# A change to a kernel

A Trainium2 kernel in Tile. Each change is traced through the code before it is run; then its result is given, and at the end why.

## The inputs

From the reference program:

~~~python
D_MODEL = 2048
BATCH = 1
SEQ = 256
DEPTH = 2
N_MEM = 256
NUM_MIXERS = 2
N_A = (DEPTH + 1) // 2
N_B = DEPTH // 2
MIX_WIDTH = (3 * D_MODEL) // 4
XA_HEADS = 4
XA_WIDTH = D_MODEL - MIX_WIDTH
XA_DIM = XA_WIDTH // XA_HEADS
HGRN_HEAD_DIM = 128
HGRN_HEADS = MIX_WIDTH // HGRN_HEAD_DIM
GLA_HEADS = 4
GLA_KEY_WIDTH = MIX_WIDTH // 2
GLA_DK = GLA_KEY_WIDTH // GLA_HEADS
GLA_DV = MIX_WIDTH // GLA_HEADS
GLA_GATE_RANK = 16
GLA_GATE_NORMALIZER = 16.0
CHUNK = 64
D_FF = ((8 * D_MODEL // 3 + 255) // 256) * 256
EPS = 1e-6
HGRN_IN = 4 * MIX_WIDTH + XA_WIDTH
GLA_IN = 2 * GLA_KEY_WIDTH + 2 * MIX_WIDTH + GLA_GATE_RANK + XA_WIDTH
kernel_name = "hgrn2_gla_interleaved_memxattn_trunk"
_drawn_inputs = setup_inputs
def setup_inputs(seed: int = 0) -> dict:
    key = jax.random.key(seed)
    ks = jax.random.split(key, 20)
    f32 = jnp.float32
    def nrm(k, shape, scale):
        return jax.random.normal(k, shape, f32) * scale
    def gain(k, shape):
        return 1.0 + 0.02 * jax.random.normal(k, shape, f32)
    return {
        "x": jax.random.normal(ks[0], (BATCH, SEQ, D_MODEL), f32),
        "mem": jax.random.normal(ks[1], (BATCH, N_MEM, D_MODEL), f32),
        "norm_mix": gain(ks[2], (DEPTH, D_MODEL)),
        "norm_ffn": gain(ks[3], (DEPTH, D_MODEL)),
        "norm_mem": gain(ks[4], (D_MODEL,)),
        "norm_final": gain(ks[5], (D_MODEL,)),
        "hgrn_w_in": nrm(ks[6], (N_A, D_MODEL, HGRN_IN), D_MODEL ** -0.5),
        "hgrn_lb_logits": nrm(ks[7], (N_A, MIX_WIDTH), 0.5),
        "hgrn_onorm": gain(ks[8], (N_A, HGRN_HEAD_DIM)),
        "gla_w_in": nrm(ks[9], (N_B, D_MODEL, GLA_IN), D_MODEL ** -0.5),
        "gla_w_gk": nrm(ks[10], (N_B, GLA_GATE_RANK, GLA_KEY_WIDTH), GLA_GATE_RANK ** -0.5),
        "gla_b_gk": nrm(ks[11], (N_B, GLA_KEY_WIDTH), 0.01),
        "gla_onorm": gain(ks[12], (N_B, GLA_DV)),
        "w_mem_kv": nrm(ks[13], (DEPTH, D_MODEL, 2 * XA_WIDTH), D_MODEL ** -0.5),
        "w_out": nrm(ks[14], (DEPTH, D_MODEL, D_MODEL), D_MODEL ** -0.5),
        "w_gate_up": nrm(ks[15], (DEPTH, D_MODEL, 2 * D_FF), D_MODEL ** -0.5),
        "w_down": nrm(ks[16], (DEPTH, D_FF, D_MODEL), D_FF ** -0.5),
    }
def setup_inputs(seed=0):
    import zlib
    import numpy as np
    out = dict(_drawn_inputs(seed))
    spreads = {}
    factors = {'norm_ffn': 2.727,
     'norm_mem': 8.0,
     'norm_final': 7.528,
     'hgrn_onorm': 4.132,
     'gla_b_gk': 25.355,
     'gla_onorm': 40.937}
    for name, (base, spread) in spreads.items():
        noise = np.random.default_rng([zlib.crc32(name.encode()), seed]).standard_normal(out[name].shape)
        drawn = base * np.exp(spread * noise) if base else spread * noise
        out[name] = __import__('jax').numpy.asarray(drawn.astype(out[name].dtype))
    for name, factor in factors.items():
        out[name] = (out[name] * factor).astype(out[name].dtype)
    return out
~~~

## The kernel

This version passes the check below. Parts that the changes do not touch are left out, as marked.

~~~python
from contextlib import ExitStack
import numpy as np
import concourse.bass as bass
import concourse.tile as tile
from concourse import mybir
from concourse._compat import with_exitstack
F32 = mybir.dt.float32
F32R = mybir.dt.float32r
BF16 = mybir.dt.bfloat16
U8 = mybir.dt.uint8
AF = mybir.ActivationFunctionType
ALU = mybir.AluOpType
AX = mybir.AxisListType
P = 128
T = 256
NT = T // P
D = 2048
KT = D // P
NQ = KT // 4
MIX = 1536
XA = 512
XH = 4
DFF = 5632
GR = 16
DK = 192
DV = 384
EPS = 1e-6
LEVELS = (1, 2, 4, 8, 16, 32, 64)
@with_exitstack
def trunk_kernel(ctx: ExitStack, tc: tile.TileContext, x, mem, norm_mix, norm_ffn, norm_mem,
                 norm_final, hgrn_w_in, hgrn_lb_logits, hgrn_onorm, gla_w_in, gla_w_gk,
                 gla_b_gk, gla_onorm, w_mem_kv, w_out, w_gate_up, w_down, c_ident, c_mask, out):
    nc = tc.nc
    const = ctx.enter_context(tc.tile_pool(name="const", bufs=1))
    wts = ctx.enter_context(tc.tile_pool(name="wts", bufs=1))
    away = ctx.enter_context(tc.tile_pool(name="away", bufs=1, space=bass.MemoryType.DRAM))
    opp = ctx.enter_context(tc.tile_pool(name="opp", bufs=8))
    work = ctx.enter_context(tc.tile_pool(name="work", bufs=1))
    small = ctx.enter_context(tc.tile_pool(name="small", bufs=4))
    psum = ctx.enter_context(tc.tile_pool(name="psum", bufs=8, space=bass.MemoryType.PSUM))
    def bank(name):
        return psum.tile([P, 512], F32, tag="bank", name=name)
    mm_ps = aux_ps = bank
    ident = const.tile([P, P], F32, name="ident")
    nc.scalar.dma_start(out=ident, in_=c_ident)
    mem_v = mem[0].rearrange("(t p) d -> p t d", p=P)
    mtok = []
    for q, tg in enumerate(("F", "K", "Q", "sc")):
        mtok.append(work.tile([P, NT, 512], F32, tag=tg, name=f"mtok{q}"))
    def load_mem(q):
        nc.sync.dma_start(out=mtok[q], in_=mem_v[:, :, q * 512:(q + 1) * 512])
    load_mem(0)
    mrow = work.tile([P, P], F32, tag="T", name="mrow")
    nc.gpsimd.memset(mrow, 0.0)
    nc.sync.dma_start(out=mrow[0:KT, :], in_=norm_mem.rearrange("(k p) -> k p", p=P))
    prow = work.tile([P, P], F32, tag="scx", name="prow")
    nc.gpsimd.memset(prow, 0.0)
    h = const.tile([P, NT, D], F32, name="h")
    mask = const.tile([P, len(LEVELS) + 1, 64], U8, name="mask")
    mhalf = const.tile([P, 32], F32, name="mhalf")
    nc.vector.memset(mhalf, -0.5)
    gm = const.tile([P, KT], F32, name="gm")
    pm = aux_ps("pm")
    nc.tensor.transpose(out=pm[:, 0:P], in_=mrow, identity=ident)
    nc.vector.tensor_copy(gm, pm[:, 0:KT])
    pv = const.tile([P, P], F32, name="pv")
    g_mix = [pv[:, 0:16], pv[:, 16:32]]
    g_ffn = [pv[:, 32:48], pv[:, 48:64]]
    g_mem = gm
    g_ho = pv[:, 76:77]
    b_gk = [pv[:, 77:81], pv[:, 81:85]]
    g_go = pv[:, 85:88]
    lbt = const.tile([P, 4, 12], F32, name="lbt")
    lb = lbt[:, 2, :]
    oml = lbt[:, 3, :]
    def load_x(i):
        x_v = x[0].rearrange("(t p) d -> p t d", p=P)
        nc.sync.dma_start(out=h[:, :, i * 512:(i + 1) * 512], in_=x_v[:, :, i * 512:(i + 1) * 512])
    def load_params():
        rows = (
            (0, norm_mix.rearrange("l (k p) -> (l k) p", p=P)),
            (32, norm_ffn.rearrange("l (k p) -> (l k) p", p=P)),
            (64, hgrn_lb_logits[0].rearrange("(k p) -> k p", p=P)),
            (76, hgrn_onorm),
            (85, gla_onorm[0].rearrange("(k p) -> k p", p=P)),
        )
        for r0, src in rows:
            nc.sync.dma_start(out=prow[r0:r0 + src.shape[0], :], in_=src)
        bgk = gla_b_gk[0].rearrange("(h c) -> h c", c=DK)
        nc.sync.dma_start(out=prow[77:81, :], in_=bgk[:, 0:P])
        nc.sync.dma_start(out=prow[81:85, 0:DK - P], in_=bgk[:, P:DK])
        maskf = work.tile([P, len(LEVELS) + 1, 64], F32, tag="Q", name="maskf")
        nc.sync.dma_start(out=maskf, in_=c_mask)
        pp = aux_ps("pp")
        nc.tensor.transpose(out=pp[:, 0:P], in_=prow, identity=ident)
        nc.vector.tensor_copy(pv, pp[:, 0:P])
        nc.gpsimd.tensor_copy(mask, maskf)
        lg = pv[:, 64:76]
        nc.vector.tensor_tensor(out=lbt[:, 0, :], in0=lg, in1=lg, op=ALU.subtract)
        nc.scalar.activation(out=lbt[:, 1, :], in_=lbt[:, 0, :], func=AF.Exp)
        nc.vector.reciprocal(out=lbt[:, 2, :], in_=lbt[:, 1, :])
        nc.vector.tensor_tensor(out=lbt[:, 1, :], in0=lbt[:, 1, :], in1=lbt[:, 2, :], op=ALU.mult)
        nc.vector.tensor_tensor(out=lb, in0=lbt[:, 1, :], in1=lbt[:, 1, :], op=ALU.subtract)
        nc.vector.tensor_scalar(out=oml, in0=lb, scalar1=-1.0, scalar2=1.0, op0=ALU.mult, op1=ALU.add)
    class Engine:
        kept = False
        def __init__(self, engine):
            self.engine = engine
        def __getattr__(self, name):
            func = getattr(self.engine, name)
            def issue(*args, **kwargs):
                ins = func(*args, **kwargs)
                if Engine.kept:
                    tc.keep_in_program_order(ins)
                return ins
            return issue
    pe, ve, ac = Engine(nc.tensor), Engine(nc.vector), Engine(nc.scalar)
    waiting = []
    def due(key, work):
        waiting.append((key, len(waiting), work))
        waiting.sort(key=lambda w: w[0])
    def mark(key):
        while waiting and waiting[0][0] <= key:
            waiting.pop(0)[2]()
    def rstd(ss, n, dim, name):
        v = small.tile([P, 8], F32, tag="rv", name=f"{name}_v")
        r = small.tile([P, 8], F32, tag="rr", name=f"{name}_r")
        ve.tensor_scalar(out=v[:, 0:n], in0=ss, scalar1=1.0 / dim, scalar2=EPS, op0=ALU.mult, op1=ALU.add)
        nc.gpsimd.tensor_tensor(out=r[:, 0:n], in0=v[:, 0:n], in1=mhalf[:, 0:n], op=ALU.pow)
        return r
    def square_sum(src, acc, name):
        junk = work.tile([P, 512], BF16, tag="junk", name=f"junk_{name}")
        ac.activation(out=junk[:, 0:src.shape[1]], in_=src, func=AF.Square, accum_out=acc)
    class Quad:
        def __init__(self, tag, name):
            self.h = opp.tile([P, 4, T], F32R, tag=tag, name=f"{name}h")
            self.l = opp.tile([P, 4, T], F32R, tag=tag, name=f"{name}l")
        def x(self, k, t):
            return self.h[:, k, t * P:(t + 1) * P], self.l[:, k, t * P:(t + 1) * P]
        def put(self, k, n, ps, gain=None):
            ho = self.h[:, k:k + n, :].rearrange("p k t -> p (k t)")
            lo = self.l[:, k:k + n, :].rearrange("p k t -> p (k t)")
            if gain is None:
                ac.activation(out=ho, in_=ps, func=AF.Copy)
                ve.tensor_tensor(out=lo, in0=ps, in1=ho.bitcast(F32), op=ALU.subtract)
            else:
                ac.activation(out=ho, in_=ps, func=AF.Copy, scale=gain)
                ve.scalar_tensor_tensor(out=lo, in0=ps, scalar=gain, in1=ho.bitcast(F32),
                                               op0=ALU.mult, op1=ALU.subtract)
    def transposes(srcs, name):
        ps = aux_ps(name)
        turns(ps, [src(t) for src in srcs for t in range(NT)])
        return ps
    def turns(ps, srcs):
        for i, src in enumerate(srcs):
            pe.matmul(ps[:, i * P:(i + 1) * P], src, ident, start=i == 0, stop=i == len(srcs) - 1,
                             is_transpose=True, skip_group_check=True)
    def make_quad(quad, src, gains, same=False):
        for j in range(2):
            ps = transposes([lambda t, k=2 * j + i: src(k, t) for i in range(2)], f"tp_{quad.h.name}{j}")
            if gains is None or same:
                quad.put(2 * j, 2, ps, gains(0) if gains else None)
            else:
                for i in range(2):
                    quad.put(2 * j + i, 1, ps[:, i * T:(i + 1) * T], gains(2 * j + i))
        return quad
    pending = []
    def later(*pieces):
        pending.extend(pieces)
    def step():
        if pending:
            piece = pending.pop(0)
            if piece:
                piece()
    def flush():
        while pending:
            step()
    n_w = [0]
    def side(shape, name):
        return wts.tile(shape, F32, tag="parts", name=name, bufs=6)
    def new_raw():
        i = n_w[0]
        n_w[0] += 1
        return i, wts.tile([P, 4, 512], F32, tag="raw", name=f"raw{i}", bufs=3)
    def split(src, name, by=2):
        n, m = src.shape[1:]
        if n == 1:
            both = wts.tile([P, 2, 1, 512], F32R, tag="part", name=f"parts{name}", bufs=2)
        else:
            both = wts.tile([P, 2, 2, 512], F32R, tag="parts", name=f"parts{name}", bufs=6)
        for k in range(0, n, by):
            j = min(k + by, n)
            ac.copy(out=both[:, 0, k:j, 0:m], in_=src[:, k:j, :])
            ve.tensor_tensor(out=both[:, 1, k:j, 0:m], in0=src[:, k:j, :],
                                    in1=both[:, 0, k:j, 0:m].bitcast(F32), op=ALU.subtract)
        return [(both[:, 0, k, 0:m], both[:, 1, k, 0:m]) for k in range(n)]
    def weights(w, k0, nk, c0, n):
        i, raw = new_raw()
        m = 1 if i == 0 else nk
        for j in range(0, nk, m):
            nc.sync.dma_start(out=raw[:, j:j + m, 0:n],
                              in_=w[(k0 + j) * P:(k0 + j + m) * P, c0:c0 + n].rearrange("(k p) c -> p k c", p=P))
        return [p for k in range(0, nk, 2) for p in split(raw[:, k:k + 2, 0:n], f"{i}_{k}", 1 if i == 0 else 2)]
    def project(quads, order, w, c0, n, name, parts=None, prep=None, by_tile=None, onto=None, key=None):
        parts = parts or [(0, n)]
        ps = [[mm_ps(f"{name}_{i}_{t}") for t in range(NT)] for i in range(len(parts))]
        if by_tile is None:
            groups = [([qi], range(NT)) for qi in range(len(order))]
        else:
            groups = [(range(len(order)), [t]) for t in range(NT)]
        got = {}
        for qis, ts in groups:
            for qi in qis:
                q = order[qi]
                if prep:
                    prep(q)
                if qi not in got:
                    got[qi] = weights(w, 4 * q, 4, c0, n)
                    if key is not None:
                        mark(key + qi)
                    if onto and qi == 0:
                        for t in range(NT):
                            ac.copy(out=ps[0][t], in_=onto(t))
                for k, (hi, lo) in enumerate(got[qi]):
                    if key is None and (k == 2 or (k == 0 and qi > 0)):
                        step()
                    first = qi == 0 and k == 0 and not onto
                    last = qi == len(order) - 1 and k == 3
                    for t in ts:
                        xh, xl = quads[q].x(k, t)
                        for i, (o, m) in enumerate(parts):
                            acc = ps[i][t][:, 0:m]
                            free = dict(skip_group_check=True) if onto else {}
                            pe.matmul(acc, xh, hi[:, o:o + m], start=first, stop=False, **free)
                            pe.matmul(acc, xh, lo[:, o:o + m], start=False, stop=False, **free)
                            pe.matmul(acc, xl, hi[:, o:o + m], start=False, stop=last, **free)
            if by_tile is not None:
                by_tile(ts[0], ps[0][ts[0]])
        return ps if len(parts) > 1 else ps[0]
    PAIRS = "SSOSSOSB"
    HOMES = (("hq", "hq"),) * 4 + (("F", "K"), ("T", "sc"), ("Q", None), ("v", "gate"))
    FACTORS = {"S": ("x10", "x00", "x01", "x11", "s", "d0", "u", "z"), "O": ("x10", "x00", "x01", "x11", "d0", "d1"),
               "B": ("x10", "x00", "x01", "x11", "s", "d0", "u", "z", "d1")}
    class Forms:
        def __init__(self, p, name):
            self.kind = PAIRS[p]
            self.names = FACTORS[self.kind]
            n = len(self.names)
            th, tl = HOMES[p]
            if tl is None:
                both = work.tile([P, 2, n, P], F32R, tag=th, name=f"{name}hl")
                self.h, self.l = both[:, 0], both[:, 1]
            else:
                pool = opp if th == "hq" else work
                self.h = pool.tile([P, n, P], F32R, tag=th, name=f"{name}h")
                self.l = pool.tile([P, n, P], F32R, tag=tl, name=f"{name}l")
            self.name = name
        def get(self, name):
            i = self.names.index(name)
            return self.h[:, i, :], self.l[:, i, :]
        def put(self, ps, gains):
            g = work.tile([P, 8, P], F32, tag="stg", name=f"{self.name}g", bufs=2)
            for k in range(2):
                ac.activation(out=g[:, 2 * k:2 * k + 2, :], in_=ps[:, 2 * k * P:(2 * k + 2) * P].rearrange(
                    "p (a t) -> p a t", t=P), func=AF.Copy, scale=gains[k])
            tt = ve.tensor_tensor
            def parts(i, j, n):
                ac.copy(out=self.h[:, i:i + n, :], in_=g[:, j:j + n, :])
                tt(out=self.l[:, i:i + n, :], in0=g[:, j:j + n, :], in1=self.h[:, i:i + n, :].bitcast(F32), op=ALU.subtract)
            if self.kind == "O":
# ... lines 271 to 273 left out
            ve.scalar_tensor_tensor(out=g[:, 4, :], in0=g[:, 0, :], scalar=-1.0, in1=g[:, 3, :],
                                           op0=ALU.mult, op1=ALU.subtract)
            tt(out=g[:, 5, :], in0=g[:, 1, :], in1=g[:, 0, :], op=ALU.subtract)
            tt(out=g[:, 6, :], in0=g[:, 3, :], in1=g[:, 5, :], op=ALU.subtract)
# ... lines 278 to 282 left out
    TIMES = {"S": (1,) * 7, "O": (0, 2, 2, 2, 2, 0, 0), "H": (0, 2, 2, 2, 1, 0, 1)}
    def load_pair(raw, w, p, c0, c1, n):
        for j, c in ((slice(0, 4, 3), c0), (slice(1, 3), c1)):
            nc.sync.dma_start(out=raw[:, j, 0:n],
                              in_=w[2 * p * P:(2 * p + 2) * P, c:c + n].rearrange("(k p) c -> p k c", p=P))
    def seven(i, raw, between=None):
# ... lines 289 to 294 left out
        tt(out=raw[:, 0:2, :], in0=raw[:, 0:4:2, :], in1=raw[:, 1:2, :].broadcast_to([P, 2, n]), op=ALU.subtract)
        tt(out=raw[:, 2, :], in0=raw[:, 2, :], in1=raw[:, 0, :], op=ALU.add)
        tt(out=raw[:, 3, :], in0=raw[:, 3, :], in1=raw[:, 2, :], op=ALU.subtract)
        t5, t7 = split(raw[:, 0:2, :], f"{i}c")
        t6, t4 = split(raw[:, 2:4, :], f"{i}d")
        return {1: ("x00", b00), 2: ("x01", b10), 3: ("z", b11), 4: ("x11", t4), 5: ("s", t5), 6: ("u", t6), 7: ("d0", t7)}
    class Pair:
        MORE = ("s", "d0", "u", "z")
        def __init__(self, name, more):
            self.main = opp.tile([P, 2, 4, P], F32R, tag="hq", name=f"{name}x")
            self.more = opp.tile([P, 2, 4, P], F32R, tag="tq", name=f"{name}m") if more else None
            self.name = name
        def x(self, k, t):
            return self.main[:, 0, 2 * k + t, :], self.main[:, 1, 2 * k + t, :]
        def get(self, name):
            if name in self.MORE:
                i = self.MORE.index(name)
                return self.more[:, 0, i, :], self.more[:, 1, i, :]
            return self.x(int(name[2]), int(name[1]))
        def put(self, ps, gains):
            v = ps.rearrange("p (a t) -> p a t", t=P)
            if self.more is None:
                for k in range(2):
                    a = slice(2 * k, 2 * k + 2)
                    ac.activation(out=self.main[:, 0, a, :], in_=v[:, a, :], func=AF.Copy, scale=gains[k])
                    ve.scalar_tensor_tensor(out=self.main[:, 1, a, :], in0=v[:, a, :], scalar=gains[k],
                                                   in1=self.main[:, 0, a, :].bitcast(F32), op0=ALU.mult, op1=ALU.subtract)
                return
            g = work.tile([P, 8, P], F32, tag="stg", name=f"{self.name}g", bufs=2)
# ... lines 324 to 327 left out
            ve.scalar_tensor_tensor(out=g[:, 4, :], in0=g[:, 1, :], scalar=-1.0, in1=g[:, 3, :],
                                           op0=ALU.mult, op1=ALU.subtract)
            tt(out=g[:, 5, :], in0=g[:, 0, :], in1=g[:, 1, :], op=ALU.subtract)
            tt(out=g[:, 6, :], in0=g[:, 3, :], in1=g[:, 5, :], op=ALU.subtract)
            tt(out=g[:, 7, :], in0=g[:, 2, :], in1=g[:, 6, :], op=ALU.subtract)
            for part, j in ((self.main, 0), (self.more, 4)):
                ac.copy(out=part[:, 0], in_=g[:, j:j + 4, :])
                tt(out=part[:, 1], in0=g[:, j:j + 4, :], in1=part[:, 0].bitcast(F32), op=ALU.subtract)
    class Pairs:
        def __init__(self, a, b):
            self.pairs = a, b
        def x(self, k, t):
            return self.pairs[k // 2].x(k % 2, t)
    def project_two(pairs, plan, w, c0, c1, n, name, give, view=lambda ps: ps):
        ps, out = {}, []
        sevens, plains = iter(range(len(PAIRS))), iter(range(plan.count("S"), len(PAIRS)))
        left = {b: plan.count("S") * (b < 8) + 2 * plan.count("-") * (b in (2, 3, 4, 8)) for b in range(1, 9)}
        def product(b, left_factor, right):
            first = b not in ps
            if first:
                ps[b] = bank(f"{name}p{b}")
            left[b] -= 1
            (xh, xl), (hi, lo) = left_factor, right
            acc = ps[b][:, 0:n]
            pe.matmul(acc, xh, hi, start=first, stop=False)
            pe.matmul(acc, xh, lo, start=False, stop=False)
            pe.matmul(acc, xl, hi, start=False, stop=left[b] == 0)
        def add(to, b, other):
            ve.tensor_tensor(out=to, in0=view(ps[b][:, 0:n]), in1=other, op=ALU.add)
        def early():
            l, r = give()
            out.extend((l(0), l(1), r(0), r(1)))
            s0, s1, e1, e0 = out
            ac.copy(out=s0, in_=view(ps[1][:, 0:n]))
            add(e1, 6, s0)
            add(s1, 7, e1)
            add(e0, 5, s1)
            add(e1, 5, e1)
        for at, kind in enumerate(plan):
            i, raw = new_raw()
            if kind == "S":
# ... lines 369 to 372 left out
                for b in (1, 6, 7, 5, 2, 4, 3) if last else (3, 2, 1, 5, 7, 6, 4):
                    product(b, pairs[p].get(todo[b][0]), todo[b][1])
                if last and at == len(plan) - 1:
                    early()
                elif len(pending) > MANY:
# ... lines 378 to 382 left out
            b11, b10 = split(raw[:, 2:4, 0:n], f"{i}b")
            if at > 0 and at == plan.rindex("S") + 1:
                early()
            for k, (lf, rt) in enumerate(((b00, b01), (b10, b11))):
                step()
                for b, t, right_factor in ((2, 0, lf), (4, 1, lf), (8, 1, rt), (3, 0, rt)):
                    if b == 8 and len(pending) > MANY:
                        step()
                    product(b, pairs[p].x(k, t), right_factor)
        for to, b in zip(out, (2, 4, 3, 8)):
            add(to, b, to)
    def project_halves(forms, kinds, w, c0, c1, name, key, keep):
        left = {b: sum(TIMES[kind][b - 1] for kind in kinds) for b in range(1, 8)}
        ps = {}
        def product(b, left_factor, right):
            first = b not in ps
            if first:
                ps[b] = bank(f"{name}p{b}")
            left[b] -= 1
            (xh, xl), (hi, lo) = left_factor, right
            pe.matmul(ps[b], xh, hi, start=first, stop=False)
            pe.matmul(ps[b], xh, lo, start=False, stop=False)
            pe.matmul(ps[b], xl, hi, start=False, stop=left[b] == 0)
# ... lines 406 to 431 left out
    SEVEN = 3
    MANY = 12
    def h_quad(hq, q, gain, ss, name, queue=later, sevens=SEVEN):
        for t in range(NT):
            square_sum(h[:, t, q * 512:(q + 1) * 512], ss[:, t, q:q + 1], f"{name}{q}{t}")
        def turn():
            both = []
            for p in (2 * q, 2 * q + 1):
                both.append(Pair(f"{name}{p}", p < sevens))
                ps = transposes([lambda t, c=(2 * p + k) * P: h[:, t, c:c + P] for k in range(2)], f"tp_{name}{p}")
                both[-1].put(ps, [gain[:, 2 * p + k:2 * p + k + 1] for k in range(2)])
            hq[q] = Pairs(*both)
            hq.setdefault("pairs", {}).update({2 * q: both[0], 2 * q + 1: both[1]})
        queue(turn)
    def h_forms(forms, n, gain, ss, name):
        for t in range(NT):
            square_sum(h[:, t, n * 512:(n + 1) * 512], ss[:, t, n:n + 1], f"{name}{n}{t}")
        def turn(p):
            forms[p] = Forms(p, f"{name}{p}")
            ps = aux_ps(f"tp_{name}{p}")
            turns(ps, [h[:, t, (2 * p + k) * P:(2 * p + k + 1) * P] for t, k in ((1, 0), (0, 0), (0, 1), (1, 1))])
            forms[p].put(ps, [gain[:, 2 * p + k:2 * p + k + 1] for k in range(2)])
        later(lambda: turn(2 * n), lambda: turn(2 * n + 1))
    def h_scale(ss, name):
        red = small.tile([P, NT], F32, tag="hred", name=f"{name}_red")
        ve.reduce_sum(out=red, in_=ss, axis=AX.X)
        return rstd(red, NT, D, name)
    def new_ss(name):
        return small.tile([P, NT, NQ], F32, tag="hss", name=name)
    def add_h(ps, c0, n):
        for t in range(NT):
            hs = h[:, t, c0:c0 + n]
            ve.tensor_tensor(out=hs, in0=ps[t][:, 0:n], in1=hs, op=ALU.add)
    memq = []
    def prep_mem(q):
        if q > 0:
            load_mem(q)
        memq.append(make_quad(Quad("tq", f"mem{q}"), lambda k, t: mtok[q][:, t, k * P:(k + 1) * P],
                              lambda k: g_mem[:, 4 * q + k:4 * q + k + 1]))
    def mem_scale():
        mss = small.tile([P, NT, 4], F32, tag="mss", name="mss", bufs=1)
        for q in range(NQ):
            for t in range(NT):
                square_sum(mtok[q][:, t, :], mss[:, t, q:q + 1], f"m{q}{t}")
        mred = small.tile([P, NT], F32, tag="mred", name="mred", bufs=1)
        ve.reduce_sum(out=mred, in_=mss, axis=AX.X)
        return rstd(mred, NT, D, "rm")
    kT, vm = [], []
    for l in range(2):
        kv = side([P, 2, XH * T], f"kv{l}")
        kT.append(kv[:, 0, :].rearrange("p (h t) -> p h t", t=T))
        vm.append(kv[:, 1, :].rearrange("p (m c) -> p m c", c=XA))
        ps = project(memq, range(NQ), w_mem_kv[l], 0, XA, f"mk{l}", prep=prep_mem if l == 0 else None)
        if l == 0:
            rm = mem_scale()
        ks = work.tile([P, NT, XA], F32, tag="stg", name=f"ks{l}", bufs=2)
        for t in range(NT):
            ac.activation(out=ks[:, t, :], in_=ps[t], func=AF.Copy, scale=rm[:, t:t + 1])
        def turn_keys(l=l, ks=ks):
            for j in range(2):
                tp = transposes([lambda t, c=2 * j + i: ks[:, t, c * P:(c + 1) * P] for i in range(2)], f"tk{l}{j}")
                ve.tensor_copy(kT[l][:, 2 * j:2 * j + 2, :].rearrange("p h t -> p (h t)"), tp)
        later(turn_keys)
        ps = project(memq, range(NQ), w_mem_kv[l], XA, XA, f"mv{l}", prep=load_x if l == 0 else None)
        if l == 0:
            load_params()
            hq, ss, first_turns = {}, new_ss("ss_x"), []
            for q in range(NQ):
                h_quad(hq, q, g_mix[0], ss, "hx", later if q > 1 else first_turns.append)
        for t in range(NT):
            ac.activation(out=vm[l][:, t, :], in_=ps[t], func=AF.Copy, scale=rm[:, t:t + 1])
    kv_out = away.tile([P, 2, XH * T], F32, name="kv_out")
    later(lambda: nc.scalar.dma_start(out=kv_out, in_=kv))
    def attention(l, ps, r, yq):
        xs = work.tile([P, NT, XA], F32, tag="stg", name=f"xs{l}", bufs=2)
# ... lines 507 to 511 left out
        def turn_queries():
            st["xT"] = xT = work.tile([P, XH, T], F32, tag="Q", name=f"xT{l}")
            for j in range(2):
                tp = transposes([lambda t, c=2 * j + i: xs[:, t, c * P:(c + 1) * P] for i in range(2)], f"tx{l}{j}")
                ve.tensor_copy(xT[:, 2 * j:2 * j + 2, :].rearrange("p h t -> p (h t)"), tp)
        def softmax(t):
            xT = st["xT"]
            prob = st["prob", t] = work.tile([P, XH, T], F32, tag="FK"[t], name=f"prob{l}{t}")
            mx, nb, sm, rs = [small.tile([P, XH], F32, tag=tg, name=f"{tg}{l}{t}") for tg in ("mx", "nb", "sm", "rs")]
            for j in range(2):
                sp = aux_ps(f"as{l}{t}{j}")
                for i in range(2):
                    pe.matmul(sp[:, i * T:(i + 1) * T], xT[:, 2 * j + i, t * P:(t + 1) * P],
                                     kT[l][:, 2 * j + i, :], start=True, stop=True)
                ve.tensor_reduce(out=mx[:, 2 * j:2 * j + 2], in_=sp.rearrange("p (h m) -> p h m", h=2),
                                        axis=AX.X, op=ALU.max)
                ve.tensor_scalar(out=nb[:, 2 * j:2 * j + 2], in0=mx[:, 2 * j:2 * j + 2],
                                        scalar1=-scale, scalar2=None, op0=ALU.mult)
                for i in range(2):
                    c = 2 * j + i
# ... lines 532 to 534 left out
            for c in range(XH):
                ve.tensor_scalar(out=prob[:, c, :], in0=prob[:, c, :],
                                        scalar1=rs[:, c:c + 1], scalar2=None, op0=ALU.mult)
        def turn_probs(m):
            pT = st["pT", m] = work.tile([P, XH, T], F32, tag=("T", "sc")[m], name=f"pT{l}{m}")
            for j in range(2):
                tp = transposes([lambda t, c=2 * j + i: st["prob", t][:, c, m * P:(m + 1) * P] for i in range(2)],
                                f"ap{l}{m}{j}")
                ve.tensor_copy(pT[:, 2 * j:2 * j + 2, :].rearrange("p h t -> p (h t)"), tp)
        def mix():
            quad = yq[3] = Quad("tq", f"y{l}_3")
            for j in range(2):
                op = aux_ps(f"ao{l}{j}")
                for i in range(2):
                    c = 2 * j + i
                    for m in range(2):
                        pe.matmul(op[:, i * T:(i + 1) * T], vm[l][:, m, c * P:(c + 1) * P],
                                         st["pT", m][:, c, :], start=m == 0, stop=m == 1)
                quad.put(2 * j, 2, op)
        later(turn_queries, None, lambda: softmax(0), lambda: softmax(1), None,
              lambda: turn_probs(0), lambda: turn_probs(1), mix)
    def decays(st, F, name):
        n = F.shape[1]
        tots = work.tile([P, n * T], F32, tag="T", name=f"T{name}")
        st["T"] = {1: F.rearrange("p n t -> p (n t)")}
        at = 0
        for m in LEVELS[:-1]:
            tv = st["T"][m].rearrange("p (b o) -> p b o", o=2)
            nb = n * T // (2 * m)
            st["T"][2 * m] = tots[:, at:at + nb]
            ve.tensor_tensor(out=st["T"][2 * m], in0=tv[:, :, 0], in1=tv[:, :, 1], op=ALU.mult)
            at += nb
    def put_queries(st, Q, n0, n, ps, scale):
        v = ps.rearrange("p (n c o) -> p n c o", n=n, o=2)
        qv = Q[:, 0, n0:n0 + n, :].rearrange("p n (c o) -> p n c o", o=2)
        t2 = st["T"][2].rearrange("p (n c) -> p n c", c=T // 2)[:, n0:n0 + n, :]
        ac.activation(out=qv[:, :, :, 0], in_=v[:, :, :, 0], func=AF.Copy, scale=scale)
        for i in range(n):
            ac.activation(out=Q[:, 1, n0 + i, :].rearrange("p (b o m) -> p b o m", o=2, m=2)[:, :, 1, :],
                                 in_=v[:, i, :, 1].rearrange("p (b m) -> p b m", m=2), func=AF.Copy, scale=scale)
        ve.scalar_tensor_tensor(out=qv[:, :, :, 1], in0=v[:, :, :, 1], scalar=scale, in1=t2,
                                       op0=ALU.mult, op1=ALU.mult)
    def gated_scores(st, heads, name):
        nh = len(heads)
        ng = NT * nh
        def place(at, cols, i, ps, m):
            rows, n = ps.shape[0], at.shape[1]
            nb = 64 // m
            ve.copy_predicated(
                out=at[0:rows].rearrange("p g (b o m) -> p g b o m", o=2, m=m)[:, :, :, cols, :],
                mask=mask[0:rows, i, :].rearrange("p (b m) -> p b m", m=m).unsqueeze(1).broadcast_to([rows, n, nb, m]),
                data=ps.rearrange("p g (b m) -> p g b m", m=m))
        def grow(m):
            Q, K = st["Q"], st["K"]
            nb = K.shape[1] * T // (2 * m)
            tv = st["T"][m].rearrange("p (b o) -> p b o", o=2)
            qv = Q[:, 0, :, :].rearrange("p n (b o m) -> p (n b) o m", o=2, m=m)[:, :, 1 if m > 1 else 0, :]
            kv = K.rearrange("p n (b o m) -> p (n b) o m", o=2, m=m)[:, :, 0, :]
            ve.tensor_tensor(out=qv, in0=qv, in1=tv[:, :, 0].unsqueeze(2).broadcast_to([P, nb, m]), op=ALU.mult)
            ve.tensor_tensor(out=kv, in0=kv, in1=tv[:, :, 1].unsqueeze(2).broadcast_to([P, nb, m]), op=ALU.mult)
        def score(ps, f, t, q, i, parts, n=P):
            pe.matmul(ps[0:n], st["K"][:, f, t * P:t * P + n], q, start=i == 0, stop=i == len(parts) - 1)
        def even_diagonal():
            sc = st["sc"] = work.tile([P, ng, P], F32, tag="sc", name=f"sc{name}")
            nc.gpsimd.memset(sc, 0.0)
            ps = aux_ps(f"sd{name}").rearrange("p (g c) -> p g c", c=64)
            for t in range(NT):
                for a, parts in enumerate(heads):
                    for i, f in enumerate(parts):
                        q = st["Q"][:, 0, f, t * P:(t + 1) * P].rearrange("p (c o) -> p c o", o=2)[:, :, 0]
                        score(ps[:, t * nh + a, :], f, t, q, i, parts)
            place(sc, 0, 0, ps[:, 0:ng, :], 1)
            grow(1)
        def pairs():
            sc = st["sc"]
            for t in range(NT):
                ps = aux_ps(f"sp{name}{t}").rearrange("p (g x c) -> p g x c", x=2, c=64)
                for a, parts in enumerate(heads):
                    for i, f in enumerate(parts):
                        q = st["Q"][:, :, f, t * P:(t + 1) * P].rearrange("p x (b o m) -> p x b o m", o=2, m=2)[:, :, :, 1, :]
                        score(ps[:, a, :, :].rearrange("p x (b m) -> p x b m", m=2), f, t, q, i, parts)
                place(sc[:, t * nh:(t + 1) * nh, :], 1, 1, ps[:, 0:nh, 1, :], 1)
                place(sc[:, t * nh:(t + 1) * nh, :], 1, 2, ps[:, 0:nh, 0, :], 2)
            grow(2)
        def level(li):
            m = LEVELS[li]
            keys = max(P - m, 96)
            ps = aux_ps(f"sl{name}{m}").rearrange("p (g c) -> p g c", c=64)
            for t in range(NT):
                for a, parts in enumerate(heads):
                    for i, f in enumerate(parts):
                        q = st["Q"][:, 0, f, t * P:(t + 1) * P].rearrange("p (b o m) -> p b o m", o=2, m=m)[:, :, 1, :]
                        score(ps[:, t * nh + a, :].rearrange("p (b m) -> p b m", m=m), f, t, q, i, parts, keys)
            place(st["sc"], 1, 1 + li, ps[0:keys, 0:ng, :], m)
            grow(m)
        def across():
            scx = st["scx"] = work.tile([P, nh, P], F32, tag="scx", name=f"scx{name}")
            px = aux_ps(f"px{name}")
            for a, parts in enumerate(heads):
                for i, f in enumerate(parts):
                    score(px[:, a * P:(a + 1) * P], f, 0, st["Q"][:, 0, f, P:T], i, parts)
            ac.copy(out=scx.rearrange("p a t -> p (a t)"), in_=px[:, 0:nh * P])
        return [even_diagonal, None, pairs, None, lambda: level(2), lambda: level(3), None, lambda: level(4),
                lambda: level(5), None, lambda: level(6), across]
    def readout(st, a, nh, t, v, ops):
        sc, scx = st["sc"], st["scx"]
        if t == 0:
            pe.matmul(ops, sc[:, a, :], v(0), start=True, stop=True)
        else:
            pe.matmul(ops, scx[:, a, :], v(0), start=True, stop=False)
            pe.matmul(ops, sc[:, nh + a, :], v(1), start=False, stop=True)
    def hgrn_group(w, g, hq, r, yq):
        st = {}
        def stages(plan, *what):
            dst = []
            def give():
                for c0, name, func in what:
                    tag, bufs = ("stg", 2) if name in "fq" else (name, 1)
                    dst.append(work.tile([P, NT, 512], F32, tag=tag, name=f"{name}s{g}", bufs=bufs))
                return [lambda t, d=d: d[:, t, :] for d in dst]
# ... lines 655 to 660 left out
        def turn_f():
            F = work.tile([P, 4, T], F32, tag="F", name=f"F{g}")
            K = st["K"] = work.tile([P, 4, T], F32, tag="K", name=f"K{g}")
            for j in range(2):
                tp = transposes([lambda t, c=2 * j + i: fs[:, t, c * P:(c + 1) * P] for i in range(2)], f"tf{g}{j}")
                for i in range(2):
                    c = 2 * j + i
                    ve.tensor_scalar(out=F[:, c, :], in0=tp[:, i * T:(i + 1) * T],
                                            scalar1=oml[:, 4 * g + c:4 * g + c + 1],
                                            scalar2=lb[:, 4 * g + c:4 * g + c + 1], op0=ALU.mult, op1=ALU.add)
            ve.tensor_scalar(out=K, in0=F, scalar1=-1.0, scalar2=1.0, op0=ALU.mult, op1=ALU.add)
            decays(st, F, f"h{g}")
        def turn_q():
            Q = st["Q"] = work.tile([P, 2, 4, T], F32, tag="Q", name=f"Q{g}")
            for j in range(2):
                tp = transposes([lambda t, c=2 * j + i: qs[:, t, c * P:(c + 1) * P] for i in range(2)], f"tq{g}{j}")
                put_queries(st, Q, 2 * j, 2, tp, 1.0)
        def read():
            for t in range(NT):
# ... lines 680 to 682 left out
                ss = small.tile([P, 4], F32, tag="oss", name=f"oss{g}{t}")
                for a in range(4):
                    square_sum(po[:, a * P:(a + 1) * P], ss[:, a:a + 1], f"o{g}{t}{a}")
                ro = rstd(ss, 4, P, f"ro{g}{t}")
                for a in range(4):
                    c = slice(a * P, (a + 1) * P)
                    ve.scalar_tensor_tensor(out=gate[:, t, c], in0=po[:, c], scalar=ro[:, a:a + 1],
                                                   in1=gate[:, t, c], op0=ALU.mult, op1=ALU.mult)
        def turn_y():
            yq[g] = make_quad(Quad("tq", f"y0_{g}"), lambda k, t: gate[:, t, k * P:(k + 1) * P], lambda k: g_ho, same=True)
        fs, qs = stages("----SSS-", (MIX, "f", AF.Sigmoid), (0, "q", AF.Silu))
        later(None, None, turn_f, turn_q, None, *gated_scores(st, [[0], [1], [2], [3]], f"h{g}"))
        v, gate = stages("----SSS-" if g < 2 else "----SS--", (2 * MIX, "v", AF.Copy), (3 * MIX, "gate", AF.Silu))
        later(*([None, None, read, None, turn_y] if g < 2 else [read, None, turn_y]))
    def hgrn(hq, r, yq):
        w = hgrn_w_in[0]
        later(*first_turns)
        ps = project(hq, (2, 3, 0, 1), w, 4 * MIX, XA, "hx")
        attention(0, [[(0, ps[t])] for t in range(NT)], r, yq)
        for g in range(3):
            hgrn_group(w, g, hq, r, yq)
    def gla_pair(w, pr, dec, decay, hq, r, yq):
        kw = MIX // 2
        st = {}
        def turn_k():
            decays(st, dec[pr], f"g{pr}")
            K = st["K"] = work.tile([P, 4, T], F32, tag="K", name=f"GK{pr}")
            for j in range(2):
                tp = transposes([lambda t, i=i: ks[:, t, j, i * P:(i + 1) * P] for i in range(2)], f"tgk{pr}{j}")
                ac.copy(out=K[:, 2 * j:2 * j + 2, :].rearrange("p h t -> p (h t)"), in_=tp)
        def turn_q():
            Q = st["Q"] = work.tile([P, 2, 4, T], F32, tag="Q", name=f"GQ{pr}")
            for j in range(2):
                tp = transposes([lambda t, i=i: qs[:, t, j, i * P:(i + 1) * P] for i in range(2)], f"tgq{pr}{j}")
                put_queries(st, Q, 2 * j, 2, tp, float(DK) ** -0.5)
        def read(a):
            hd = 2 * pr + a
            for t in range(NT):
                po = aux_ps(f"gpo{hd}{t}")
                readout(st, a, 2, t, lambda s: v[a][:, s, :], po[:, 0:DV])
                ss = small.tile([P, 4], F32, tag="oss", name=f"goss{hd}{t}")
                square_sum(po[:, 0:DV], ss[:, 0:1], f"go{hd}{t}")
                ro = rstd(ss[:, 0:1], 1, DV, f"gro{hd}{t}")
                ve.scalar_tensor_tensor(out=gate[a][:, t, :], in0=po[:, 0:DV], scalar=ro[:, 0:1],
                                               in1=gate[a][:, t, :], op0=ALU.mult, op1=ALU.mult)
        def turn_y(a):
            hd = 2 * pr + a
            for i in range(3):
                f = 3 * hd + i
                q, k = divmod(f, 4)
                if k == 0:
                    yq[q] = Quad("tq", f"y1_{q}")
                tp = transposes([lambda t: gate[a][:, t, i * P:(i + 1) * P]], f"ty1_{f}")
                yq[q].put(k, 1, tp[:, 0:T], g_go[:, i:i + 1])
        dst = []
        def give():
            for name in "kq":
                dst.append(work.tile([P, NT, 2, T], F32, tag="stg", name=f"gs{name}{pr}", bufs=2))
                nc.gpsimd.memset(dst[-1][:, :, :, DK:T], 0.0)
            return [lambda t, d=d: d[:, t, :, 0:DK] for d in dst]
        project_two(hq["pairs"], "------S-", w, kw + pr * 2 * DK, pr * 2 * DK, 2 * DK, f"gk{pr}", give,
# ... lines 744 to 753 left out
        for a in range(2):
            def give():
                for dst, tag in ((gate, "gate"), (v, "v")):
                    dst.append(work.tile([P, NT, DV], F32, tag=tag, name=f"g{tag}{pr}{a}"))
                return [lambda t, d=d[a]: d[:, t, :] for d in (gate, v)]
# ... lines 759 to 764 left out
    def gla(hq, r, yq):
# ... lines 766 to 772 left out
        wgk = gk[:, 0:4, :]
        nc.gpsimd.memset(wgk, 0.0)
        nc.sync.dma_start(out=wgk[0:GR, :, 0:DK], in_=gla_w_gk[0].rearrange("r (h c) -> r h c", c=DK))
        psx = [project(hq, range(NQ), w, 3 * MIX + i * half, half, f"gx{i}") for i in range(2)]
        low = gk[:, 4, :].rearrange("p (t c) -> p t c", c=P)
        nc.gpsimd.memset(low, 0.0)
        for t in range(NT):
            ac.activation(out=low[:, t, 0:GR], in_=psx[0][t][:, 0:GR], func=AF.Copy, scale=r[:, t:t + 1])
        lowT = gk[:, 5, :]
        dec = {}
        def turn_low():
            tp = transposes([lambda t: low[:, t, :]], "tlow")
            ve.tensor_copy(lowT, tp[:, 0:T])
        def decay(pr):
            F = dec[pr] = work.tile([P, 4, T], F32, tag="F", name=f"GF{pr}")
            ab = work.tile([P, 4, T], F32, tag="stg", name=f"ab{pr}", bufs=2)
            for a in range(2):
                hd = 2 * pr + a
                zp = aux_ps(f"zp{hd}")
                for j in range(2):
                    pe.matmul(zp[:, j * T:(j + 1) * T], wgk[:, hd, j * P:(j + 1) * P], lowT,
                                     start=True, stop=True)
                for j in range(2):
                    zs = zp[:, j * T:(j + 1) * T]
                    bz = b_gk[j][:, hd:hd + 1]
                    ac.activation(out=ab[:, 2 * a + j, :], in_=zs, func=AF.Abs, bias=bz)
                    ve.tensor_scalar(out=F[:, 2 * a + j, :], in0=zs, scalar1=bz, scalar2=0.0,
                                            op0=ALU.add, op1=ALU.min)
            abf = ab.rearrange("p n t -> p (n t)")
            Ff = F.rearrange("p n t -> p (n t)")
# ... lines 803 to 810 left out
    PARTS = ((0,), (1, 2), (3, 4), (5, 6), (7, 8), (9, 10))
    KINDS = ("SHOSHOSO", "HHOSSOSO", "SHOSSOSO", "SSOSSOHS", "SSOSSOSS")
    WHEN = (dict(sums=101, gate=101, turn=((102, 103), (104, 105)), back=(13, 101)),
            dict(sums=10, gate=12, turn=((12, 100), (12, 100)), back=(100, 101)),
            dict(sums=10, gate=12, turn=((12, 101), (12, 101)), back=(100, 101)),
            dict(sums=10, gate=11, turn=((13, 101), (13, 101)), back=(13, 101)))
    def ffn(l, forms, r, after, tail=None):
        sq = {}
        def up_block(b):
            ps = project_halves(forms, KINDS[min(b, 4)], w_gate_up[l], 512 * b, DFF + 512 * b, f"f{l}_{b}_",
                                100 * b, 0 if b else 3)
            when = WHEN[min(b, 3)]
            got = {}
            def sums():
                got["e"] = e = work.tile([P, NT, 512], F32, tag="stg", name=f"e{l}_{b}", bufs=2)
                got["s"] = s = work.tile([P, NT, 512], F32, tag="stg", name=f"s{l}_{b}", bufs=2)
                e0, e1, s0, s1 = e[:, 0, :], e[:, 1, :], s[:, 0, :], s[:, 1, :]
                ac.copy(out=e0, in_=ps[1])
                for out, p, q in ((s0, 2, e0), (e1, 6, e0), (s1, 7, e1), (e1, 5, e1), (e0, 5, s1),
                                  (s1, 4, s1), (e1, 3, e1)):
                    ve.tensor_tensor(out=out, in0=ps[p], in1=q, op=ALU.add)
            def gate():
                e, s = got["e"], got["s"]
                for t in range(NT):
                    ac.activation(out=s[:, t, :], in_=s[:, t, :], func=AF.Silu, scale=r[:, t:t + 1])
                for t in range(NT):
                    ve.scalar_tensor_tensor(out=s[:, t, :], in0=e[:, 1 - t, :], scalar=r[:, t:t + 1], in1=s[:, t, :],
                                            op0=ALU.mult, op1=ALU.mult)
            def turn(j):
                if j == 0:
                    sq[b] = Quad("tq", f"s{l}_{b}")
                got[j] = transposes([lambda t, c=(2 * j + i) * P: got["s"][:, t, c:c + P] for i in range(2)],
                                    f"tp_{sq[b].h.name}{j}")
            due(100 * b + when["sums"], sums)
            due(100 * b + when["gate"], gate)
            for j, (k0, k1) in enumerate(when["turn"]):
                due(100 * b + k0, lambda j=j: turn(j))
                due(100 * b + k1, lambda j=j: sq[b].put(2 * j, 2, got[j]))
        def down(i, n, key, back):
            if i == len(PARTS) - 1:
                if n == NQ - 1 and tail:
                    flush()
                    project(sq, PARTS[i], w_down[l], 512 * n, 512, f"fd{l}_{i}_{n}", by_tile=tail)
                    return
                ps = project(sq, PARTS[i], w_down[l], 512 * n, 512, f"fd{l}_{i}_{n}")
                add_h(ps, 512 * n, 512)
                after(n)
                return
            hs = h[:, :, 512 * n:512 * n + 512]
            ps = project(sq, PARTS[i], w_down[l], 512 * n, 512, f"fd{l}_{i}_{n}", onto=lambda t: hs[:, t, :], key=key)
            def give_back():
                for t in range(NT):
                    ac.copy(out=hs[:, t, :], in_=ps[t])
            due(back, give_back)
        todo = []
        for b in range(DFF // 512):
            up_block(b)
            todo += [(i, n) for i, part in enumerate(PARTS) if part[-1] == b - 1 for n in range(NQ)]
            for j in range(2):
                if todo:
                    down(*todo.pop(0), 100 * b + 10 + 2 * j, 100 * b + WHEN[min(b, 3)]["back"][j])
        mark(100 * (DFF // 512 + 1))
        Engine.kept = False
        for n in range(NQ):
            down(len(PARTS) - 1, n, None, None)
    flush()
    r = h_scale(ss, "rx")
    for l in range(2):
        yq = {}
        (hgrn if l == 0 else gla)(hq, r, yq)
        hq2, ss2 = {}, new_ss(f"ss_f{l}")
        for n in range(NQ):
            ps = project(yq, (3, 0, 1, 2), w_out[l], 512 * n, 512, f"wo{l}_{n}", prep=lambda q: q == 2 and n == 0 and flush())
            add_h(ps, 512 * n, 512)
            h_forms(hq2, n, g_ffn[l], ss2, f"hf{l}_")
        r2 = h_scale(ss2, f"rf{l}")
        ss = new_ss(f"ss_n{l}")
        if l == 0:
            hq = {}
            ffn(0, hq2, r2, lambda n: h_quad(hq, n, g_mix[1], ss, "hm1_", sevens=2))
            r = h_scale(ss, "rm1")
        else:
            gf = []
            def close(n, t):
                hs = h[:, t, n * 512:(n + 1) * 512]
                square_sum(hs, ss[:, t, n:n + 1], f"fin{n}{t}")
                if n < NQ - 1:
                    ve.tensor_tensor(out=hs, in0=hs, in1=gf[-1][:, n % 2 * 512:(n % 2 + 1) * 512], op=ALU.mult)
            def last(n):
                if n % 2 == 0:
                    gf.append(work.tile([P, 1024], F32, tag="stg", name=f"gf{n}", bufs=2))
                    nc.scalar.dma_start(out=gf[-1], in_=norm_final[n * 512:n * 512 + 1024].partition_broadcast(P))
                for t in range(NT):
                    close(n, t)
            out_v = out[0].rearrange("(t p) d -> p t d", p=P)
            def tail(t, ps):
                hs = h[:, t, D - 512:D]
                ve.tensor_tensor(out=hs, in0=ps, in1=hs, op=ALU.add)
                close(NQ - 1, t)
                red = small.tile([P, NT], F32, tag="hred", name=f"fin_red{t}")
                ve.reduce_sum(out=red[:, 0:1], in_=ss[:, t, :], axis=AX.X)
                r = rstd(red[:, 0:1], 1, D, f"rfin{t}")
                for c0, c1 in ((0, 512), (1024, 1536), (512, 1024), (1536, D)):
                    hs = h[:, t, c0:c1]
                    if c0 == 1024:
                        ac.activation(out=hs, in_=hs, func=AF.Copy, scale=r[:, 0:1])
                    elif c1 < D:
                        ve.tensor_scalar(out=hs, in0=hs, scalar1=r[:, 0:1], scalar2=None, op0=ALU.mult)
                    else:
                        ve.scalar_tensor_tensor(out=hs, in0=hs, scalar=r[:, 0:1], in1=gf[-1][:, 512:1024],
                                                       op0=ALU.mult, op1=ALU.mult)
                    (nc.scalar if c0 >= 1024 else nc.sync).dma_start(out=out_v[:, t, c0:c1], in_=hs)
            ffn(1, hq2, r2, last, tail)
_INS = ['x', 'mem', 'norm_mix', 'norm_ffn', 'norm_mem', 'norm_final', 'hgrn_w_in', 'hgrn_lb_logits',
        'hgrn_onorm', 'gla_w_in', 'gla_w_gk', 'gla_b_gk', 'gla_onorm', 'w_mem_kv', 'w_out',
        'w_gate_up', 'w_down']
_OUTS = [((1, T, D), 'float32')]
def _constants():
    ident = np.eye(P, dtype=np.float32)
    mask = np.zeros((P, len(LEVELS) + 1, 64), np.float32)
    for c in range(64):
        mask[2 * c, 0, c] = 1
        mask[2 * c:2 * c + 2, 1, c] = 1
        for i, m in enumerate(LEVELS[1:]):
            b = c // m
            mask[2 * b * m:(2 * b + 1) * m, 2 + i, c] = 1
    return {'ident': ident, 'mask': mask}
def kernel(**inputs):
    import concourse.bacc as _bacc
    from concourse.bass_utils import run_bass_kernel_spmd as _run
    nc = _bacc.Bacc("TRN2", target_bir_lowering=False, num_devices=1)
    arrays, args = {}, []
    given = {name: np.ascontiguousarray(inputs[name]) for name in _INS}
    for name, a in {**given, **_constants()}.items():
        arrays[f"in_{name}_dram"] = a
        args.append(nc.dram_tensor(f"in_{name}_dram", a.shape, mybir.dt.from_np(a.dtype), kind="ExternalInput").ap())
    for i, (shape, dtype) in enumerate(_OUTS):
        dt = mybir.dt.from_np(np.dtype(dtype))
        args.append(nc.dram_tensor(f"out_{i}_dram", shape, dt, kind="ExternalOutput").ap())
    with tile.TileContext(nc) as tc:
        trunk_kernel(tc, *args)
    r = _run(nc, [arrays], core_ids=[0])
    return r.results[0]["out_0_dram"]
~~~

## The check

Each version is built for the chip and then run in the instruction-level simulator with its race detector on. The run must end, and the outputs must be finite and agree with the reference within bounds. A version can fail by a data race, a semaphore race, a deadlock, NaN or inf, wrong values, a read of memory that it has not written, or a refusal by the build. The simulator fills memory that was never written with NaN and refuses most reads of bytes that still belong to an earlier tile. Tile gives a tile its slot at its first write; tiles of one tag take their slots in the order in which the code first writes them, while other ready work may be reordered; a deadlock over slots is found when the kernel is built.

## Change 1, to the kernel above

~~~diff
--- before.py
+++ after.py
@@ -61,6 +61,8 @@
     nc.vector.memset(mhalf, -0.5)
     gm = const.tile([P, KT], F32, name="gm")
     pm = aux_ps("pm")
+    for i in range(9):
+        nc.tensor.matmul(pm[:, P:2 * P], prow, prow, start=True, stop=True)
     nc.tensor.transpose(out=pm[:, 0:P], in_=mrow, identity=ident)
     nc.vector.tensor_copy(gm, pm[:, 0:KT])
     pv = const.tile([P, P], F32, name="pv")
@@ -218,9 +220,9 @@
                     got[qi] = weights(w, 4 * q, 4, c0, n)
                     if key is not None:
                         mark(key + qi)
-                    if onto and qi == 0:
-                        for t in range(NT):
-                            ac.copy(out=ps[0][t], in_=onto(t))
+                if onto and qi == 0:
+                    for t in ts:
+                        ac.copy(out=ps[0][t], in_=onto(t))
                 for k, (hi, lo) in enumerate(got[qi]):
                     if key is None and (k == 2 or (k == 0 and qi > 0)):
                         step()
@@ -850,7 +852,8 @@
             if i == len(PARTS) - 1:
                 if n == NQ - 1 and tail:
                     flush()
-                    project(sq, PARTS[i], w_down[l], 512 * n, 512, f"fd{l}_{i}_{n}", by_tile=tail)
+                    project(sq, PARTS[i], w_down[l], 512 * n, 512, f"fd{l}_{i}_{n}", by_tile=tail,
+                            onto=lambda t: h[:, t, D - 512:D])
                     return
                 ps = project(sq, PARTS[i], w_down[l], 512 * n, 512, f"fd{l}_{i}_{n}")
                 add_h(ps, 512 * n, 512)
@@ -904,12 +907,15 @@
                     close(n, t)
             out_v = out[0].rearrange("(t p) d -> p t d", p=P)
             def tail(t, ps):
-                hs = h[:, t, D - 512:D]
-                ve.tensor_tensor(out=hs, in0=ps, in1=hs, op=ALU.add)
-                close(NQ - 1, t)
                 red = small.tile([P, NT], F32, tag="hred", name=f"fin_red{t}")
-                ve.reduce_sum(out=red[:, 0:1], in_=ss[:, t, :], axis=AX.X)
-                r = rstd(red[:, 0:1], 1, D, f"rfin{t}")
+                ve.reduce_sum(out=red[:, 0:1], in_=ss[:, t, 0:NQ - 1], axis=AX.X)
+                ve.tensor_scalar(out=red[:, 1:2], in0=red[:, 0:1], scalar1=1.0 / D, scalar2=EPS, op0=ALU.mult, op1=ALU.add)
+                square_sum(ps, ss[:, t, NQ - 1:NQ], f"fin{NQ - 1}{t}")
+                v = small.tile([P, 8], F32, tag="rv", name=f"rfin{t}_v")
+                r = small.tile([P, 8], F32, tag="rr", name=f"rfin{t}_r")
+                ve.tensor_scalar(out=v[:, 0:1], in0=ss[:, t, NQ - 1:NQ], scalar1=1.0 / D, scalar2=red[:, 1:2],
+                                 op0=ALU.mult, op1=ALU.add)
+                nc.gpsimd.tensor_tensor(out=r[:, 0:1], in0=v[:, 0:1], in1=mhalf[:, 0:1], op=ALU.pow)
                 for c0, c1 in ((0, 512), (1024, 1536), (512, 1024), (1536, D)):
                     hs = h[:, t, c0:c1]
                     if c0 == 1024:
@@ -917,7 +923,7 @@
                     elif c1 < D:
                         ve.tensor_scalar(out=hs, in0=hs, scalar1=r[:, 0:1], scalar2=None, op0=ALU.mult)
                     else:
-                        ve.scalar_tensor_tensor(out=hs, in0=hs, scalar=r[:, 0:1], in1=gf[-1][:, 512:1024],
+                        ve.scalar_tensor_tensor(out=hs, in0=ps, scalar=r[:, 0:1], in1=gf[-1][:, 512:1024],
                                                        op0=ALU.mult, op1=ALU.mult)
                     (nc.scalar if c0 >= 1024 else nc.sync).dma_start(out=out_v[:, t, c0:c1], in_=hs)
             ffn(1, hq2, r2, last, tail)
~~~

### Trace

1. The hunks in order:
 - Hunk 1 adds nine fp32 matmuls, `prow` by `prow`, into `pm[:, P:2 * P]`, ahead of the transpose into `pm[:, 0:P]`. It touches tag "scx" and one PSUM bank.
 - Hunk 2 moves the `onto` copy out of `if qi not in got` and loops over `ts` instead of `range(NT)`.
 - Hunk 3 passes `onto=lambda t: h[:, t, D - 512:D]` to the tail projection.
 - Hunk 4 rewrites the start of `tail`: no add into `h`, a sum of three `ss` columns, a square sum straight from `ps`, and hand-written `v` and `r` in tags "rv" and "rr".
 - Hunk 5 makes the last scaling read `ps` instead of `hs`.

2. Hunk 1, who writes `prow`? `nc.gpsimd.memset(prow, 0.0)` covers all [128, 128] fp32 before these matmuls in program order, so nothing unwritten is read. Output is 128 columns, bytes 512 to 1023 of a 2 KiB bank. Each matmul has start=True and stop=True, so no group stays open. The transpose then writes columns 0 to 127, and `nc.vector.tensor_copy(gm, pm[:, 0:KT])` reads only columns 0 to 15. Clearing bits does not clear data, and nothing reads columns 128 to 255.

3. Hunk 1, neighbours. The later row loads in `load_params` write `prow` after the nine reads. That write-after-read pair is on a tracked tile and gets a wait. The matmuls need only the memset, not `ident`. No tile is added, so the order of first writes in "scx" and "bank" is unchanged: `prow` is still written first by its memset, and `pm` is now first written by a matmul at the same place in the sequence. No later tile moves ahead.

4. Hunk 2 for ordinary `down` calls (`by_tile` None). Groups are `([0], range(2))` and so on, with each qi visited once. At qi=0 `weights` runs, then `mark(key + 0)`, then copies for t=0 and t=1. Before the change the order was the same. For qi=1 nothing is copied. With `onto` None the condition is false. These calls emit the same instructions.

5. Hunk 3, the tail call: PARTS[5] = (9, 10), so `order` has two entries and the groups are `(range(2), [0])` and `(range(2), [1])`.
 - Group t=0, qi=0: weights loaded, `ps[0][0]` copied from `h[:, 0, 1536:2048]`, then 12 matmuls. qi=1: weights loaded, no copy, 12 matmuls, the last with stop=True. Then tail(0).
 - Group t=1, qi=0: `got` holds the weights, and the copy now stands outside that test, so `ps[0][1]` is filled from `h[:, 1, 1536:2048]`. Then 24 matmuls and tail(1).
 Does either bank go unseeded? No: `for t in ts` covers each tile once.

6. Does the seed survive? `first = qi == 0 and k == 0 and not onto` is False, so no matmul has start=True. The Trainium skill's PSUM page says a matmul without the clearing flag adds only where the written-bit is set, and that ScalarE writes do not set it. A nonzero seed therefore depends on every bit of the bank being set by its previous users, and this has to be traced.

7. Who used the banks before the tail? A bank would have clear bits if its last user wrote less than 512 columns after a start, or restarted its second half.
 - Such users include attention scores (`start=True` per half), `zp` in `decay`, the 384-wide products of `project_two`, `tp[:, 0:T]` turns, and `po[:, 0:DV]`. All belong to the mixers.
 - After them come the output projections (512 wide), `h_forms` turns (four 128-wide transposes, start only on i==0, fp32 transposes that set bits), and eleven `up_block` calls. Each of those opens seven banks with `pe.matmul(ps[b], ...)` over the whole bank, start only on the first.
 - Down projections are 512 wide: with start they set all bits; with `onto` they keep them. The `turn` transposes cover 4 x 128 columns.

8. Could one of the eight slots miss all of this? For blocks b>=1 `sums` is due at 100b+10 and reads the seven banks; two `down` banks and two turn banks per block come on top, over eleven blocks. Seven live banks of eight plus the further tiles force use of the eighth. Pending mixer pieces are drained too: `flush` is called inside the first output projection, and once more before the tail. Between the last block and the tail only the n=0..2 projections run, 512 wide with start. For layer 1 `after` is `last`, which uses no PSUM. Every bit is set, so the tail adds onto its seed.

9. Is the seed the final residual? `give_back` for n=3 of parts 0 to 4 writes `h[:, :, 1536:2048]`. The last, i=4, is issued at b=10 with key at most 1101, and `mark(1200)` drains it before the last downs. `last(0..2)` touches only columns below 1536. The seed is right, and part 5 is added in the bank.

10. PSUM write rule: `ac.copy` writes fp32 [128, 512], exactly one bank, 4-byte elements. The group check is off through `free`. ACT writes bank t=1 while PE may still write bank t=0: different tiles, so different banks.

11. Hunk 4. `ss[:, t, 0:3]` was written by `close(n, t)` for n=0,1,2, so the reduce reads written bytes. `red[:, 1:2]` becomes sum3/D + EPS, inside a [128, 2] tile. `square_sum(ps, ss[:, t, 3:4])` reads 512 PSUM columns into `junk[:, 0:512]`, legal for ScalarE. `v` = ss3/D + red1, the same quantity as the old total/D + EPS. `scalar2=red[:, 1:2]` is fp32 [P, 1] beside an immediate; the VectorE page allows each scalar to be either kind. `r[:, 0:1]` is the -0.5 power with `mhalf[:, 0:1]`, SBUF only, legal on GpSimd. "rv", "rr" and "hred" have 4 slots and each holds one tile per t; the old tiles there have finished readers, so no cycle forms.

12. Hunk 5. The last branch takes in0=`ps` (PSUM), in1=`gf[-1][:, 512:1024]` (SBUF): one PSUM tensor input only. `gf[-1]` is the n=2 tile holding `norm_final[1024:2048]`, so its second half matches columns 1536 to 2047. The output overwrites `h[:, t, 1536:2048]`, whose seed read on ACT comes earlier through the matmuls. `c0 == 1024` and the two lower ranges still read `h`, already multiplied by gain in `close`.

13. Bank conflict: ACT reads `ps` for the squares, and VectorE reads the same bank only after `r`, which depends on `ss` from that ACT instruction. PE's last write precedes both by a tracked dependency.

14. The added banks, tags and SBUF amount to nothing: `v` and `r` replace those from `rstd`. The left-out lines do not bear on the changed statements, except the inner order of `project_halves`, whose printed products are whole-bank.

15. Weighing. No fault is found. The riskiest new access is the nonzero seed in the tail's banks; it is closed by the whole-bank `pe.matmul(ps[b], xh, hi, start=first, stop=False)` and the 512-wide projections just before it. The second risk is the immediate-plus-pointer `tensor_scalar`. The forecast is a pass.

Verdict before the run: it passes the check (chance of passing: 91 in 100).

### Result

The version passed the check.

## Why change 1 passed

A near version read memory that it had not written, or went out of bounds:

~~~text
RuntimeError: Attempt to read data for psum tensor fd1_5_3_0_1_18094 (id: 592) accessed memory that's potentially conflicting with
  - fd1_4_3_0_1_17780 (line 42, id: 582)
~~~

From that version to this one:

~~~diff
--- before.py
+++ after.py
@@ -221,7 +221,7 @@
                     if key is not None:
                         mark(key + qi)
-                    if onto and qi == 0:
-                        for t in ts:
-                            ac.copy(out=ps[0][t], in_=onto(t))
+                if onto and qi == 0:
+                    for t in ts:
+                        ac.copy(out=ps[0][t], in_=onto(t))
                 for k, (hi, lo) in enumerate(got[qi]):
                     if key is None and (k == 2 or (k == 0 and qi > 0)):
~~~

The easiest place to break was the seed of the second token tile in the tail projection. With `by_tile=tail` the groups are `(range(2), [0])` and `(range(2), [1])`. `got` already holds the weights when the second group starts. The copy `ac.copy(out=ps[0][t], in_=onto(t))` now stands outside `if qi not in got`, under `if onto and qi == 0` with `for t in ts`, so each group seeds its own bank.

The near version kept that block inside `if qi not in got`. Its copy ran for t=0 only, and the bank of t=1 had no first write except matmuls. Because `first` includes `not onto`, none of them has start=True. The message names `fd1_5_3_0_1`, which is layer 1, part 5, n=3, t=1, and says its read met bytes of `fd1_4_3_0_1`. The reader was likely the first accumulating matmul; the message names no instruction.

The rule comes from the code, the message and the PSUM page of the Trainium skill: without the clearing flag a matmul adds to what the bank holds where the bit is set. The seed also needs those bits set, since ScalarE does not set them. The whole-bank products and 512-wide projections that ran before support this, and the pass confirms it for the simulator only; on a chip it was not run.

The trace in hindsight. The forecast was right. Step 5 decided it: it ran both groups and found that the moved copy fills `ps[0][1]` in the second one. Step 8 is false in "two `down` banks and two turn banks per block": from b=1 two `down` calls run per block and each opens NT = 2 banks, so four down banks. Step 7 is incomplete where it says that all such users belong to the mixers: `pm` and `pp` also write less than a bank and belong to no mixer, though they come long before the tail. Step 8's conclusion that all eight slots were covered rests on an assumed slot order and on left-out lines of `project_halves`; the pass settles that doubt for the built schedule in the simulator. The pass also settles the immediate beside `red[:, 1:2]` in one `tensor_scalar`, the doubt of step 15.

To carry over. When a seed copy replaces start=True and the loop is grouped by tile, check that every tile's bank gets its copy even when the weights are cached from an earlier group. Check as well that the bank's last users left the written-bits set over the whole width.
